# A change to a kernel

A Trainium2 kernel in Tile. Each change is traced through the code before it is run; then its result is given, and at the end why.

## The inputs

From the reference program:

~~~python
D_MODEL = 1024
BATCH = 1
SEQ = 2048
DEPTH = 1
D_MIX = D_MODEL
HEAD_DIM = 64
A_WIDTH = D_MIX // 4
A_BLOCKS = A_WIDTH // HEAD_DIM
A_BLOCK = HEAD_DIM
CONV_W = 4
LRU_C = 8.0
B_WIDTH = 3 * D_MIX // 8
B_HEADS = B_WIDTH // HEAD_DIM
B_DK = HEAD_DIM
B_DV = HEAD_DIM
B_FDIM = B_HEADS * B_DK
CHUNK = 64
C_WIDTH = D_MIX - A_WIDTH - B_WIDTH
C_HEADS = C_WIDTH // HEAD_DIM
C_HEAD = HEAD_DIM
C_LORA_W = 64
C_LORA_A = 64
C_LORA_G = 128
C_COLS = 3 * C_WIDTH + C_LORA_W + C_LORA_A + C_LORA_G
P_SIZES = (A_WIDTH, A_WIDTH, B_FDIM, B_FDIM, B_WIDTH, B_WIDTH, C_COLS)
P_WIDTH = 2 * A_WIDTH + 2 * B_FDIM + 2 * B_WIDTH + C_COLS
D_FF = -(-8 * D_MODEL // (3 * 256)) * 256
NORM_EPS = 1e-6
GN_EPS = 64e-5
kernel_name = 'hybrid_rglru_hgrn2_rwkv7_block'
_first_inputs = setup_inputs
_narrow_inputs = setup_inputs
~~~

The reference program's inputs, by name, type and shape:

~~~text
x: float32 [1, 2048, 1024]
c: float32 [1, 1024]
norm1_g: float32 [1, 1024]
norm2_g: float32 [1, 1024]
ada_w: float32 [1, 1024, 6144]
ada_b: float32 [1, 6144]
w_in: float32 [1, 1024, 3456]
conv_w: float32 [1, 4, 256]
conv_b: float32 [1, 256]
rg_w: float32 [1, 4, 64, 64]
rg_b: float32 [1, 256]
ig_w: float32 [1, 4, 64, 64]
ig_b: float32 [1, 256]
lru_lam: float32 [1, 256]
hgrn_lb: float32 [1, 384]
rwkv_mu: float32 [1, 1408]
rwkv_w0: float32 [1, 384]
rwkv_w_up: float32 [1, 64, 384]
rwkv_a0: float32 [1, 384]
rwkv_a_up: float32 [1, 64, 384]
rwkv_g_up: float32 [1, 128, 384]
rwkv_k_k: float32 [1, 384]
rwkv_k_a: float32 [1, 384]
rwkv_r_k: float32 [1, 6, 64]
rwkv_lnx_w: float32 [1, 384]
rwkv_lnx_b: float32 [1, 384]
mix_beta: float32 [1, 1024]
w_out: float32 [1, 1024, 1024]
ffn_w_gate: float32 [1, 1024, 2816]
ffn_w_up: float32 [1, 1024, 2816]
ffn_w_down: float32 [1, 2816, 1024]
final_g: float32 [1024]
~~~

## The kernel

This version passes the check below.

~~~python
from contextlib import contextmanager
import numpy as np
import concourse.bass as bass
import concourse.tile as tile
from concourse import mybir
from concourse._compat import with_exitstack
F = mybir.dt.float32
R = mybir.dt.float32r
I8 = mybir.dt.int8
AF = mybir.ActivationFunctionType
OP = mybir.AluOpType
PSUM = bass.MemoryType.PSUM
T = 2048
D = 1024
FF = 2816
TB = 512
KC = D // 128
NB = T // TB
NF = FF // 128
NIN = 27
NCH = TB // 64
NG = TB // 128
EPS = 1e-6
GN_EPS = 64e-5
DEC = 0.6065306597126334
PCOLS = {}
IN_ORDER = (25, 26, 19, 16, 22, 7, 4, 10, 13, 0, 2, 20, 17, 23, 8, 5, 11, 14, 1, 3, 21, 18, 24, 9, 6, 12, 15)
def _param_cols():
    n = 0
    for name, k in (("c", 8), ("n1", 8), ("n2", 8), ("ada_b", 48), ("conv_w", 8), ("conv_b", 2), ("rg_b", 2),
                    ("ig_b", 2), ("lam", 2), ("lb", 3), ("mu", 11), ("w0", 3), ("a0", 3), ("k_k", 3), ("k_a", 3),
                    ("r_k", 3), ("lnx_w", 3), ("lnx_b", 3), ("beta", 8), ("final_g", 8)):
        PCOLS[name] = (n, n + k)
        n += k
    return n
NPAR = _param_cols()
@with_exitstack
def hybrid_kernel(ctx, tc, x, par, ada_w, w_in, rgw, igw, w_up, a_up, g_up, w_out,
                  w_gate, w_upf, w_down, cst, msk, out):
    nc = tc.nc
    V, A, G, PE, SP = nc.vector, nc.scalar, nc.gpsimd, nc.tensor, nc.sync
    cp = ctx.enter_context(tc.tile_pool(name="cp", bufs=1))
    dp = ctx.enter_context(tc.tile_pool(name="dp", bufs=1))
    mp = ctx.enter_context(tc.tile_pool(name="mp", bufs=1))
    pp = ctx.enter_context(tc.tile_pool(name="pp", bufs=1, space=PSUM))
    clock = {"feed": 0, "mix": 1000000, "dense": 2000000}
    @contextmanager
    def level(name):
        outer = tc.cur_priority
        tc.cur_priority = clock[name]
        yield
        clock[name] = tc.cur_priority
        tc.cur_priority = outer
    def act(o, i, f=AF.Copy, **k):
        return A.activation(o, i, f, **k)
    def stt(o, a, s, b, op0, op1):
        return V.scalar_tensor_tensor(o, a, s, b, op0=op0, op1=op1)
    def ts(o, a, s1, s2, op0, op1):
        return V.tensor_scalar(o, a, s1, s2, op0=op0, op1=op1)
    NBUF = {"tr": 10, "th": 8}
    def tile_of(tag, dt=F):
        return mp.tile([128, 520], dt, name=tag, bufs=NBUF[tag])
    def tr_():
        return tile_of("tr")[:, 0:TB]
    def tr65_():
        return tile_of("tr").rearrange("p (c t) -> p c t", t=65)
    def th_():
        return tile_of("th")[:, 0:TB]
    def bank(tag, bufs):
        return pp.tile([128, 512], F, name=tag, bufs=bufs)
    def pm_():
        return bank("pm", 2)
    def ph_():
        return bank("ph", 2)
    def xs_():
        return dp.tile([128, TB], F, name="xs", bufs=11)
    def parts_():
        return dp.tile([128, TB], R, name="hh", bufs=16), dp.tile([128, TB], R, name="hl", bufs=16)
    P = cp.tile([128, NPAR], F, name="P")
    SP.dma_start(P, par)
    def pc(name, i=0):
        a, b = PCOLS[name]
        assert a + i < b
        return P[:, a + i:a + i + 1]
    def pcs(name):
        a, b = PCOLS[name]
        return P[:, a:b]
    C = mp.tile([128, 384 + 520], F, name="C")
    SP.dma_start(C, cst[:, 128:])
    ident = C[:, 0:128]
    cen = C[:, 128:256]
    gmask = C[:, 256:384]
    d0 = C[:, 384:904]
    M = mp.tile([128, 6, 64], I8, name="M")
    def raw_w(src):
        w = dp.tile([128, TB], F, name="wr", bufs=3)
        SP.dma_start(w[:, :src.shape[1]], src)
        return w
    V.tensor_copy(M.rearrange("p l t -> p (l t)"), raw_w(msk)[:, 0:384])
    cs = cp.tile([128, 8], F, name="cs")
    act(cs, pcs("c"), AF.Sigmoid)
    V.tensor_mul(cs, cs, pcs("c"))
    ab = PCOLS["ada_b"][0]
    Q = cp.tile([128, 80], F, name="Q")
    A1, B1 = Q[:, 64:72], Q[:, 72:80]
    aones = cp.tile([128, 128], R, name="aones")
    V.memset(aones.bitcast(F), 1.0)
    bones = cp.tile([128, 128], R, name="bones")
    V.tensor_copy(bones, raw_w(cst[:, 0:128])[:, 0:128])
    ones = cp.tile([128, 128], F, name="ones")
    V.memset(ones, 1.0)
    epsc = cp.tile([128, 3], F, name="epsc")
    V.memset(epsc[:, 0:1], EPS)
    V.memset(epsc[:, 1:2], GN_EPS)
    V.memset(epsc[:, 2:3], 1e-12)
    eps_n, eps_g, eps_k = epsc[:, 0:1], epsc[:, 1:2], epsc[:, 2:3]
    Q2 = cp.tile([128, 32], F, name="Q2")
    omu, nkk, oka, lb, olb = Q[:, 0:11], Q[:, 11:14], Q[:, 14:17], Q[:, 17:20], Q[:, 20:23]
    sp, nsp8, sp8 = Q[:, 24:26], Q[:, 26:28], Q[:, 28:30]
    s1, s2, s3 = Q[:, 32:35], Q[:, 35:38], Q[:, 38:41]
    A2, B2, G1, G2 = Q2[:, 0:8], Q2[:, 8:16], Q2[:, 16:24], Q2[:, 24:32]
    ts(omu, pcs("mu"), -1.0, 1.0, OP.mult, OP.add)
    ts(nkk, pcs("k_k"), -1.0, None, OP.mult, OP.bypass)
    ts(oka, pcs("k_a"), -1.0, 1.0, OP.mult, OP.add)
    V.tensor_sub(s1, pcs("lb"), pcs("lb"))
    act(s1, s1, AF.Exp)
    V.reciprocal(s2, s1)
    V.tensor_mul(s1, s1, s2)
    V.tensor_sub(lb, s1, s1)
    ts(olb, lb, -1.0, 1.0, OP.mult, OP.add)
    act(s1[:, 0:2], pcs("lam"), AF.Abs)
    act(s1[:, 0:2], s1[:, 0:2], AF.Exp, scale=-1.0)
    ts(s2[:, 0:2], s1[:, 0:2], 1.0, None, OP.add, OP.bypass)
    act(s3[:, 0:2], s2[:, 0:2], AF.Ln)
    ts(s2[:, 0:2], s2[:, 0:2], -1.0, None, OP.add, OP.bypass)
    ts(sp, s2[:, 0:2], 0.0, None, OP.is_equal, OP.bypass)
    V.tensor_add(s2[:, 0:2], s2[:, 0:2], sp)
    V.tensor_add(s3[:, 0:2], s3[:, 0:2], sp)
    V.reciprocal(s2[:, 0:2], s2[:, 0:2])
    V.tensor_mul(s3[:, 0:2], s3[:, 0:2], s2[:, 0:2])
    V.tensor_mul(s3[:, 0:2], s3[:, 0:2], s1[:, 0:2])
    ts(s2[:, 0:2], pcs("lam"), -1.0, 0.0, OP.mult, OP.max)
    V.tensor_add(sp, s2[:, 0:2], s3[:, 0:2])
    ts(nsp8, sp, -8.0, None, OP.mult, OP.bypass)
    ts(sp8, sp, 8.0, None, OP.mult, OP.bypass)
    wau = mp.tile([128, 384], F, name="wau")
    SP.dma_start(wau[0:64], w_up)
    SP.dma_start(wau[64:128], a_up)
    gup = mp.tile([128, 384], F, name="gup")
    SP.dma_start(gup, g_up)
    rgt = mp.tile([128, 2, 128], F, name="rgt")
    igt = mp.tile([128, 2, 128], F, name="igt")
    for j in range(2):
        SP.dma_start(rgt[:, j, :], rgw[j])
        SP.dma_start(igt[:, j, :], igw[j])
    ADA = {0: B1, 1: A1, 2: G1, 3: B2, 4: A2, 5: G2}
    def ada_tile(w, part, half, k):
        c = part * D + half * 512
        SP.dma_start(w, ada_w[k * 128:(k + 1) * 128, c:c + 512])
    def ada_products(p, w, k, start):
        for j in range(4):
            PE.matmul(p[:, j:j + 1], w[:, j * 128:(j + 1) * 128], cs[:, k:k + 1], start=(start and j == 0), stop=False,
                      skip_group_check=True)
    def ada_scale(part):
        if part in (1, 4):
            dst = ADA[part]
            stt(dst, dst, 1.0, pcs("n1" if part == 1 else "n2"), OP.add, OP.mult)
    def ada_first(part):
        p = ph_()
        for half in range(2):
            for k in range(KC):
                w = tile_of(("tr", "th")[k % 2])[:, 0:TB]
                ada_tile(w, part, half, k)
                ada_products(p[:, half * 4:half * 4 + 4], w, k, half == 0 and k == 0)
        o = ab + part * 8
        V.tensor_add(ADA[part], p[:, 0:8], P[:, o:o + 8])
        ada_scale(part)
    def ada_rest():
        for part in range(2, 6):
            dst, o = ADA[part], ab + part * 8
            for half in range(2):
                h = slice(half * 4, half * 4 + 4)
                with level("feed"):
                    acc = xs_()
                for k in range(KC):
                    with level("feed"):
                        w = dp.tile([128, TB], F, name="wr", bufs=3)
                        ada_tile(w, part, half, k)
                        if k:
                            stt(acc, w, cs[:, k:k + 1], acc, OP.mult, OP.add)
                        else:
                            ts(acc, w, cs[:, k:k + 1], None, OP.mult, OP.bypass)
                    yield
                with level("feed"):
                    p = bank("pd", 2)
                    for j in range(4):
                        PE.matmul(p[:, j:j + 1], acc[:, j * 128:(j + 1) * 128], ones[:, 0:1], start=(j == 0), stop=False,
                                  skip_group_check=True)
                    V.tensor_add(dst[:, h], p[:, 0:4], P[:, o:o + 8][:, h])
            with level("feed"):
                ada_scale(part)
    def split(src, hi, lo):
        act(hi, src)
        G.tensor_sub(lo, src, hi.bitcast(F))
    def split_v(src, hi, lo):
        act(hi, src)
        V.tensor_sub(lo, src, hi.bitcast(F))
    def load_w(src, fn):
        ws = []
        with level("feed"):
            for c in range(0, src.shape[1], TB):
                n = min(TB, src.shape[1] - c)
                w = raw_w(src[:, c:c + n])
                hi = dp.tile([128, TB], R, name="wh", bufs=4)
                lo = dp.tile([128, TB], R, name="wl", bufs=4)
                fn(w[:, :n], hi[:, :n], lo[:, :n])
                ws.append((hi, lo))
        return ws
    def project(h, ws):
        p = bank("pd", 2)
        n, tot = 0, 3 * len(h)
        with level("dense"):
            for k, (hh, hl) in enumerate(h):
                wh, wl = ws[k // 4]
                c = slice((k % 4) * 128, (k % 4 + 1) * 128)
                for a, b in ((wh, hh), (wh, hl), (wl, hh)):
                    PE.matmul(p, a[:, c], b, start=(n == 0), stop=(n == tot - 1))
                    n += 1
        return p
    def blocksum(src, p, tag):
        hi = tile_of(tag, R)[:, 0:TB]
        lo = tile_of(tag, R)[:, 0:TB]
        split_v(src, hi, lo)
        PE.matmul(p, bones, hi, start=True, stop=False)
        PE.matmul(p, bones, lo, start=False, stop=True)
        return p
    def rsqrt_of(r, p, scale, eps):
        act(r, p, AF.Ln, scale=scale, bias=eps)
        act(r, r, AF.Exp, scale=-0.5)
        return r
    def square_sum(s, t):
        q = xs_()
        act(q, t, AF.Square)
        if s is None:
            return q
        V.tensor_add(s, s, q)
        return s
    def rstd_of(s):
        hi, lo = parts_()
        split_v(s, hi, lo)
        p = bank("pd", 2)
        PE.matmul(p, aones, hi, start=True, stop=False)
        PE.matmul(p, aones, lo, start=False, stop=True)
        r = dp.tile([128, TB], F, name="rstd", bufs=2)
        return rsqrt_of(r, p, 1.0 / D, eps_n)
    def load_x(src, b, k):
        t = xs_()
        SP.dma_start(t, src[k, :, b * TB:(b + 1) * TB])
        return t
    def make_h(xt, rs, gain, shift, keep):
        hs = []
        for k in range(KC):
            t = xs_() if keep else xt[k]
            V.tensor_mul(t, xt[k], rs)
            act(t, t, AF.Identity, scale=gain[:, k:k + 1], bias=shift[:, k:k + 1])
            h = parts_()
            split(t, *h)
            hs.append(h)
        return hs
    pcar = cp.tile([128, 11], F, name="pcar")
    V.memset(pcar, 0.0)
    Hc = cp.tile([128, 3, 64], F, name="Hc")
    V.memset(Hc, 0.0)
    pd = tc.dram_tile([NIN, 128, T], F, name="pd")
    yd = tc.dram_tile([KC, 128, T], F, name="yd")
    def load_p(t, c, b):
        SP.dma_start(t, pd[c, :, b * TB:(b + 1) * TB])
        return t
    def shifted(b, i, t):
        p = tile_of("tr")
        V.tensor_copy(p[:, 7:8], pcar[:, i:i + 1])
        load_p(p[:, 8:520], 16 + i, b)
        V.tensor_copy(pcar[:, i:i + 1], p[:, 519:520])
        act(t, p[:, 8:520], AF.Copy, scale=omu[:, i:i + 1])
        stt(t, p[:, 7:519], pc("mu", i), t, OP.mult, OP.add)
        return t
    def lora(b):
        t1 = mp.tile([128, TB], F, name="l1", bufs=1)
        shifted(b, 9, t1)
        act(t1[0:64], t1[0:64], AF.Tanh)
        t2 = mp.tile([128, TB], F, name="l2", bufs=1)
        shifted(b, 10, t2)
        act(t2, t2, AF.Sigmoid)
        return t1, t2
    HD = ((slice(0, 64), slice(64, 128)), (slice(64, 128), slice(0, 64)))
    def after(i, j):
        tc.add_manual_dep(i.ins, j.ins.name,
                          mybir.DependencyInfo(mybir.DependencyClass.NoSync, mybir.DependencyReason.DATA),
                          reason="a whole-array product between two row tiles")
    def c64(t):
        return t.rearrange("p (c t) -> p c t", t=64)
    def rwkv(b, pr, lr):
        cols = slice(pr * 128, (pr + 1) * 128)
        l1, l2 = lr
        k = shifted(b, 3 + pr, tr_())
        pz = pm_()
        PE.matmul(pz, wau[0:64, cols], l1[0:64], start=True, stop=True)
        sc = tr65_()
        V.memset(sc[:, :, 0:1], 0.0)
        act(sc[:, :, 1:65], c64(pz), AF.Sigmoid, bias=pc("w0", pr))
        pz = pm_()
        PE.matmul(pz, wau[64:128, cols], l1[64:128], start=True, stop=True)
        a = tr_()
        act(a, pz, AF.Sigmoid, bias=pc("a0", pr))
        cum = tr65_()
        V.tensor_tensor_scan(cum.rearrange("p c t -> p (c t)"), d0, sc.rearrange("p c t -> p (c t)"), 0.0,
                             op0=OP.mult, op1=OP.add)
        E = tr65_()
        act(E, cum, AF.Exp, scale=-DEC)
        Ei = tr_()
        act(c64(Ei), cum[:, :, 1:65], AF.Exp, scale=DEC)
        sq = tr_()
        act(sq, k, AF.Square, scale=pc("k_k", pr))
        rn = rsqrt_of(sq, blocksum(sq, pm_(), "tr"), 1.0, eps_k)
        kap = tr_()
        stt(kap, k, nkk[:, pr:pr + 1], rn, OP.mult, OP.mult)
        KG = mp.tile([128, 2, NCH, 128], F, name="KG", bufs=1)
        BK = mp.tile([128, NCH, 128], F, name="BK", bufs=1)
        GB = mp.tile([128, NCH, 128], F, name="GB", bufs=1)
        VS = mp.tile([128, 2, NCH, 64], F, name="VS", bufs=1)
        for e in range(2):
            s, o = HD[e]
            V.tensor_mul(KG[s, e, :, 0:64], c64(kap)[s], E[s, :, 0:64])
        stt(kap, kap, -1.0, a, OP.mult, OP.mult)
        for e in range(2):
            s, o = HD[e]
            V.tensor_mul(BK[s, :, e * 64:e * 64 + 64], c64(kap)[s], c64(Ei)[s])
        ts(a, a, pc("k_a", pr), oka[:, pr:pr + 1], OP.mult, OP.add)
        V.tensor_mul(k, k, a)
        for e in range(2):
            s, o = HD[e]
            V.tensor_mul(BK[s, :, 64 - e * 64:128 - e * 64], c64(k)[s], c64(Ei)[s])
        r = shifted(b, pr, tr_())
        for e in range(2):
            s, o = HD[e]
            V.tensor_mul(KG[s, e, :, 64:128], c64(r)[s], E[s, :, 1:65])
        we = mp.tile([128, NCH], F, name="we", bufs=2)
        V.tensor_copy(we, E[:, :, 64])
        stt(r, r, pc("r_k", pr), k, OP.mult, OP.mult)
        v = shifted(b, 6 + pr, tr_())
        pb = blocksum(r, pm_(), "tr")
        p = pm_()
        for g in range(NG):
            PE.matmul(p[:, g * 128:(g + 1) * 128], v[:, g * 128:(g + 1) * 128], cen, start=True, stop=True)
        p4 = p.rearrange("p (g v) -> p g v", v=128)
        for e in range(2):
            s, o = HD[e]
            for par in range(2):
                src = p4[par * 64:par * 64 + 64, :, e * 64:e * 64 + 64]
                if e:
                    V.tensor_copy(VS[o, e, par:NCH:2, :], src)
                else:
                    act(VS[o, e, par:NCH:2, :], src)
        bonus = v
        V.tensor_mul(bonus, v, pb)
        for q in range(0, NCH, 4):
            for e in range(2):
                s, o = HD[e]
                p = pm_()
                for c in range(q, q + 4):
                    PE.matmul(p[:, (c - q) * 128:(c - q + 1) * 128], BK[s, c, :], KG[s, e, c, :], start=True, stop=True)
                pv = p.rearrange("p (c t) -> p c t", t=128)
                V.tensor_mul(GB[s, q:q + 4, :], pv[s], gmask[s, None, :].to_broadcast([64, 4, 128]))
                V.tensor_mul(KG[o, e, q:q + 4, :], pv[o], gmask[o, None, :].to_broadcast([64, 4, 128]))
        for q in range(0, NCH, 4):
            p = pm_()
            for c in range(q, q + 4):
                PE.transpose(p[:, (c - q) * 128:(c - q + 1) * 128], BK[:, c, :], ident)
            act(BK[:, q:q + 4, :], p.rearrange("p (c t) -> p c t", t=128))
        nd = tc.dram_tile([128, NCH, 64], F, name=f"nd{b}_{pr}")
        SP.dma_start(nd, GB[:, :, 0:64])
        NL = mp.tile([32, 32, 32], F, name="NL", bufs=1)
        for blk in range(4):
            b2 = blk % 2
            SP.dma_start(NL[blk * NCH:(blk + 1) * NCH],
                         nd[32 * blk:32 * blk + 32, :, 32 * b2:32 * b2 + 32].rearrange("j c i -> c j i"))
        V.memset(NL.rearrange("p a b -> p (a b)")[:, 0:1024:33], 1.0)
        for j in range(1, 31):
            n = 31 - j
            tmp = mp.tile([32, 240], F, name="ftmp", bufs=1)
            tv = tmp[:, :n * j].rearrange("p (c i) -> p c i", i=n)
            V.tensor_mul(tv, NL[:, 0:j, j:j + 1].to_broadcast([32, j, n]),
                         NL[:, j:j + 1, j + 1:32].to_broadcast([32, j, n]))
            V.tensor_add(NL[:, 0:j, j + 1:32], NL[:, 0:j, j + 1:32], tv)
        xd = tc.dram_tile([32, 32, 32], F, name=f"xd{b}_{pr}")
        SP.dma_start(xd, NL)
        for blk in range(4):
            b2 = blk % 2
            SP.dma_start(GB[32 * blk:32 * blk + 32, :, 32 * b2:32 * b2 + 32],
                         xd[blk * NCH:(blk + 1) * NCH].rearrange("l c i -> c l i"))
        XT = tr_().rearrange("p (two c t) -> p two c t", two=2, t=32)
        X1, TTt = XT[:, 0], XT[:, 1]
        for e in range(2):
            lo, up = slice(64 * e, 64 * e + 32), slice(64 * e + 32, 64 * e + 64)
            for c in range(NCH):
                V.transpose(X1[lo, c, :], GB[lo, c, 0:32])
            p = pm_()
            pv = p.rearrange("p (c t) -> p c t", t=64)
            for c in range(NCH):
                PE.matmul(pv[up, c, 0:32], GB[lo, c, 32:64], X1[lo, c, :], start=True, stop=True)
            V.tensor_copy(TTt[up], pv[up, :, 0:32])
            p = pm_()
            pv = p.rearrange("p (c t) -> p c t", t=64)
            for c in range(NCH):
                PE.matmul(pv[lo, c, 0:32], TTt[up, c, :], GB[up, c, 32:64], start=True, stop=True)
            V.tensor_copy(GB[lo, :, 32:64], pv[lo, :, 0:32])
        for e in range(2):
            s, o = HD[e]
            V.tensor_copy(VS[s, e, 0, :], Hc[s, pr, :])
        py = bank("py", 1)
        for c in range(NCH):
            pcn = pp.tile([128, 3, 64], F, name="pc", bufs=1)
            for e in range(2):
                s, o = HD[e]
                PE.matmul(pcn[s, 0, :], KG[:, e, c, 0:64], VS[:, e, c, :], start=True, stop=True)
            hw = mp.tile([128, 64], F, name="hw", bufs=2)
            w = we[:, c:c + 1]
            for e in range(2):
                s, o = HD[e]
                act(hw[s], VS[s, e, c, :], AF.Copy, scale=w[s])
            rs = mp.tile([128, 64], F, name="rs", bufs=2)
            V.tensor_copy(rs, pcn[:, 0, :])
            prev = None
            for e in range(2):
                s, o = HD[e]
                i1 = PE.matmul(pcn[s, 1, :], GB[s, c, 0:64], rs[s], start=True, stop=True)
                if prev is not None:
                    after(i1, prev)
                prev = PE.matmul(py[s, c * 64:c * 64 + 64], VS[:, e, c, :], KG[:, e, c, 64:128], start=(c == 0),
                                 stop=False, skip_group_check=True)
                after(prev, i1)
            V.tensor_copy(VS[0:64, 0, c, :], pcn[0:64, 1, :])
            V.tensor_copy(VS[64:128, 1, c, :], pcn[64:128, 1, :])
            last = None
            for e in range(2):
                s, o = HD[e]
                i1 = PE.matmul(py[s, c * 64:c * 64 + 64], VS[s, e, c, :], GB[s, c, 64:128], start=False, stop=True,
                               skip_group_check=True)
                i2 = PE.matmul(pcn[s, 2, :], BK[:, c, e * 64:e * 64 + 64], VS[:, e, c, :], start=True, stop=True)
                after(i2, i1)
                if last is not None:
                    after(i1, last)
                last = i2
            for e in range(2):
                s, o = HD[e]
                dst = VS[s, e, c + 1, :] if c + 1 < NCH else Hc[s, pr, :]
                stt(dst, pcn[s, 2, :], w[s], hw[s], OP.mult, OP.add)
        y = tr_()
        act(y, py)
        sq = tr_()
        act(sq, y, AF.Square)
        rn = rsqrt_of(sq, blocksum(sq, pm_(), "tr"), 1.0 / 64, eps_g)
        V.tensor_mul(y, y, rn)
        ts(y, y, pc("lnx_w", pr), pc("lnx_b", pr), OP.mult, OP.add)
        V.tensor_add(y, y, bonus)
        pg = pm_()
        PE.matmul(pg, gup[:, cols], l2, start=True, stop=True)
        stt(y, pg, pc("beta", 5 + pr), y, OP.mult, OP.mult)
        SP.dma_start(yd[5 + pr, :, b * TB:(b + 1) * TB], y)
    Sc = cp.tile([128, 3, 64], F, name="Sc")
    V.memset(Sc, 0.0)
    def hgrn(b, pr):
        p = load_p(th_(), 7 + pr, b)
        f = th_()
        act(f, p, AF.Sigmoid)
        k = th_()
        act(k, p, AF.Sigmoid, scale=-1.0)
        ts(f, f, olb[:, pr:pr + 1], lb[:, pr:pr + 1], OP.mult, OP.add)
        ts(k, k, olb[:, pr:pr + 1], None, OP.mult, OP.bypass)
        p = load_p(th_(), 4 + pr, b)
        q = th_()
        stt(q, p, 0.125, f, OP.mult, OP.mult)
        qk = th_()
        stt(qk, p, 0.125, k, OP.mult, OP.mult)
        v = load_p(th_(), 10 + pr, b)
        pb = blocksum(qk, ph_(), "th")
        od = qk
        V.tensor_mul(od, v, pb)
        VS = mp.tile([128, 2, NCH, 64], F, name="VS2", bufs=1)
        AQ = mp.tile([128, 2, NCH, 64], F, name="AQ", bufs=1)
        p = ph_()
        for g in range(NG):
            PE.transpose(p[:, g * 128:(g + 1) * 128], v[:, g * 128:(g + 1) * 128], ident)
        p4 = p.rearrange("p (g v) -> p g v", v=128)
        for e in range(2):
            s, o = HD[e]
            for par in range(2):
                act(VS[o, e, par:NCH:2, :], p4[par * 64:par * 64 + 64, :, e * 64:e * 64 + 64])
        dl = th_()
        dv, off = f, 0
        for l in range(6):
            for e in range(2):
                s, o = HD[e]
                p = ph_()
                for c in range(NCH):
                    cc = slice(c * 64, c * 64 + 64)
                    PE.matmul(p[o, cc], k[s, cc], q[s, cc], start=True, stop=True)
                if l == 0:
                    V.memset(AQ[o, e], 0.0)
                V.copy_predicated(AQ[o, e], M[o, None, l, :].to_broadcast([64, NCH, 64]), c64(p)[o])
            w = 1 << l
            nb = TB // (2 * w)
            qv = q.rearrange("p (n two w) -> p n two w", two=2, w=w)
            kv = k.rearrange("p (n two w) -> p n two w", two=2, w=w)
            ev = dv.rearrange("p (n two) -> p n two", two=2)
            V.tensor_mul(qv[:, :, 1, :], qv[:, :, 1, :], ev[:, :, 0:1].to_broadcast([128, nb, w]))
            G.tensor_mul(kv[:, :, 0, :], kv[:, :, 0, :], ev[:, :, 1:2].to_broadcast([128, nb, w]))
            nd = dl[:, off:off + nb]
            G.tensor_mul(nd, ev[:, :, 0], ev[:, :, 1])
            dv, off = nd, off + nb
        for e in range(2):
            s, o = HD[e]
            act(AQ[s, e], c64(q)[s])
        KT = c64(th_())
        p = ph_()
        for g in range(NG):
            PE.transpose(p[:, g * 128:(g + 1) * 128], k[:, g * 128:(g + 1) * 128], ident)
        p4 = p.rearrange("p (g v) -> p g v", v=128)
        for e in range(2):
            s, o = HD[e]
            for par in range(2):
                act(KT[o, par:NCH:2, :], p4[par * 64:par * 64 + 64, :, e * 64:e * 64 + 64])
        for e in range(2):
            s, o = HD[e]
            p = ph_()
            for c in range(NCH):
                PE.matmul(p[s, c * 64:c * 64 + 64], KT[o, c, :], VS[o, e, c, :], start=True, stop=True)
            V.tensor_copy(VS[s, e, 0, :], Sc[s, pr, :])
            for c in range(NCH):
                dst = VS[s, e, c + 1, :] if c + 1 < NCH else Sc[s, pr, :]
                stt(dst, VS[s, e, c, :], dv[s, c:c + 1], p[s, c * 64:c * 64 + 64], OP.mult, OP.add)
        po = ph_()
        for e in range(2):
            s, o = HD[e]
            for c in range(NCH):
                PE.matmul(po[s, c * 64:c * 64 + 64], VS[:, e, c, :], AQ[:, e, c, :], start=True, stop=True)
        V.tensor_add(od, od, po)
        sq = th_()
        act(sq, od, AF.Square)
        rn = rsqrt_of(sq, blocksum(sq, ph_(), "th"), 1.0 / 64, eps_n)
        V.tensor_mul(od, od, rn)
        p = load_p(th_(), 13 + pr, b)
        sg = th_()
        act(sg, p, AF.Sigmoid)
        V.tensor_mul(sg, p, sg)
        stt(od, od, pc("beta", 2 + pr), sg, OP.mult, OP.mult)
        SP.dma_start(yd[2 + pr, :, b * TB:(b + 1) * TB], od)
    ccar = cp.tile([128, 2, 3], F, name="ccar")
    V.memset(ccar, 0.0)
    hcar = cp.tile([128, 2], F, name="hcar")
    V.memset(hcar, 0.0)
    def rglru(b, j):
        up = tile_of("th")
        V.tensor_copy(up[:, 5:8], ccar[:, j, :])
        load_p(up[:, 8:520], j, b)
        V.tensor_copy(ccar[:, j, :], up[:, 517:520])
        up = up[:, 5:520]
        u = th_()
        ts(u, up[:, 0:TB], pc("conv_w", j), pc("conv_b", j), OP.mult, OP.add)
        for i in range(1, 4):
            stt(u, up[:, i:i + TB], pc("conv_w", 2 * i + j), u, OP.mult, OP.add)
        p = ph_()
        PE.matmul(p, rgt[:, j, :], u, start=True, stop=True)
        r = th_()
        act(r, p, AF.Sigmoid, bias=pc("rg_b", j))
        p = ph_()
        PE.matmul(p, igt[:, j, :], u, start=True, stop=True)
        i_ = th_()
        act(i_, p, AF.Sigmoid, bias=pc("ig_b", j))
        V.tensor_mul(u, u, i_)
        th = i_
        act(th, r, AF.Tanh, scale=sp8[:, j:j + 1])
        a = th_()
        act(a, r, AF.Exp, scale=nsp8[:, j:j + 1])
        act(r, a, AF.Square)
        stt(th, r, 1.0, th, OP.add, OP.mult)
        act(th, th, AF.Sqrt)
        if b == 0:
            V.memset(th[:, 0:1], 1.0)
        V.tensor_mul(u, u, th)
        y = th_()
        V.tensor_tensor_scan(y, a, u, hcar[:, j:j + 1], op0=OP.mult, op1=OP.add)
        V.tensor_copy(hcar[:, j:j + 1], y[:, TB - 1:TB])
        p = load_p(th_(), 2 + j, b)
        g = th_()
        act(g, p, AF.Square)
        ts(g, g, 0.044715, 1.0, OP.mult, OP.add)
        V.tensor_mul(g, p, g)
        act(g, g, AF.Sigmoid, scale=1.5957691216057308)
        V.tensor_mul(g, p, g)
        V.tensor_mul(y, y, g)
        sq = th_()
        act(sq, y, AF.Square)
        rn = rsqrt_of(sq, blocksum(sq, ph_(), "th"), 1.0 / 64, eps_n)
        stt(y, y, pc("beta", j), rn, OP.mult, OP.mult)
        SP.dma_start(yd[j, :, b * TB:(b + 1) * TB], y)
    def norm1(b):
        xt, s = [], None
        for k in range(KC):
            xt.append(load_x(x, b, k))
            s = square_sum(s, xt[-1])
        return make_h(xt, rstd_of(s), A1, B1, False)
    def w_in_products(bs, hs, extra):
        for n, c in enumerate(IN_ORDER):
            ws = load_w(w_in[c], split)
            for i, b in enumerate(bs):
                p = project(hs[i], ws)
                with level("feed"):
                    t = xs_()
                    if (n + i) % 2:
                        act(t, p)
                    else:
                        V.tensor_copy(t, p)
                    SP.dma_start(pd[c, :, b * TB:(b + 1) * TB], t)
                next(extra, None)
    def mixers(b):
        with level("mix"):
            lr = lora(b)
            rwkv(b, 0, lr)
            hgrn(b, 0)
            rglru(b, 0)
            rwkv(b, 1, lr)
            hgrn(b, 1)
            rglru(b, 1)
            rwkv(b, 2, lr)
            hgrn(b, 2)
    def load_y(b):
        ys = []
        for k in range(KC):
            t = load_x(yd, b, k)
            y = parts_()
            split(t, *y)
            ys.append(y)
        return ys
    def w_out_products(b, ys):
        x1, s = [], None
        for d in range(KC):
            ws = load_w(w_out[d], split_v)
            t = load_x(x, b, d)
            p = project(ys, ws)
            stt(t, p, G1[:, d:d + 1], t, OP.mult, OP.add)
            s = square_sum(s, t)
            x1.append(t)
        return x1, rstd_of(s)
    def ffn_up(h, f):
        p = project(h, load_w(w_gate[f], split_v))
        t = xs_()
        act(t, p, AF.Silu)
        p = project(h, load_w(w_upf[f], split_v))
        V.tensor_mul(t, p, t)
        g = parts_()
        split(t, *g)
        return g
    def ffn(b, x1, rs):
        h = make_h(x1, rs, A2, B2, True)
        gs, s, ys = [], None, None
        for f0 in range(0, NF, 4):
            n = min(4, NF - f0)
            while len(gs) < min(f0 + n + (2 if f0 + n + 2 >= NF else 1), NF):
                gs.append(ffn_up(h, len(gs)))
            if len(gs) == NF and ys is None and b + 1 < NB:
                ys = load_y(b + 1)
            for d in range(KC):
                p = project(gs[f0:f0 + n], load_w(w_down[d][:, f0 * 128:(f0 + n) * 128], split_v))
                stt(x1[d], p, G2[:, d:d + 1], x1[d], OP.mult, OP.add)
                if f0 + n == NF:
                    s = square_sum(s, x1[d])
        rs = rstd_of(s)
        for d in range(KC):
            stt(x1[d], x1[d], pc("final_g", d), rs, OP.mult, OP.mult)
            SP.dma_start(out[d, :, b * TB:(b + 1) * TB], x1[d])
        return ys
    with level("feed"):
        ada_first(1)
        ada_first(0)
    extra = ada_rest()
    for b0 in range(0, NB, 2):
        bs = range(b0, min(b0 + 2, NB))
        with level("feed"):
            hs = [norm1(b) for b in bs]
        w_in_products(bs, hs, extra)
    for _ in extra:
        pass
    mixers(0)
    ys = load_y(0)
    for b in range(NB):
        if b + 1 < NB:
            mixers(b + 1)
        with level("feed"):
            ys = ffn(b, *w_out_products(b, ys))
def _arrays(inputs):
    f = {k: np.asarray(v) for k, v in inputs.items()}
    cols = {"c": f["c"], "n1": f["norm1_g"], "n2": f["norm2_g"], "ada_b": f["ada_b"], "conv_w": f["conv_w"],
            "conv_b": f["conv_b"], "rg_b": f["rg_b"], "ig_b": f["ig_b"], "lam": f["lru_lam"], "lb": f["hgrn_lb"],
            "mu": f["rwkv_mu"], "w0": f["rwkv_w0"], "a0": f["rwkv_a0"], "k_k": f["rwkv_k_k"], "k_a": f["rwkv_k_a"],
            "r_k": f["rwkv_r_k"], "lnx_w": f["rwkv_lnx_w"], "lnx_b": f["rwkv_lnx_b"], "beta": f["mix_beta"],
            "final_g": f["final_g"]}
    par = np.concatenate([cols[n].reshape(-1, 128) for n in PCOLS], axis=0).T
    def chunks(w):
        k, n = w.shape
        return w.reshape(k // 128, 128, n // 128, 128).transpose(2, 1, 0, 3).reshape(n // 128, 128, k)
    def diag(w):
        o = np.zeros((2, 128, 128), w.dtype)
        for j in range(2):
            o[j, :64, :64] = w[2 * j]
            o[j, 64:, 64:] = w[2 * j + 1]
        return o
    cst = np.zeros((128, 512 + 520), np.float32)
    i = np.arange(128)
    same = (i[:, None] // 64 == i[None, :] // 64).astype(np.float32)
    cst[:, 128:256] = np.eye(128)
    cst[:, 0:128] = same
    cst[:, 256:384] = np.eye(128) - same / 64
    s, t = (i % 64)[:, None], np.arange(64)[None, :]
    cst[:, 384:448] = s < t
    cst[:, 448:512] = s <= t
    cst[:, 512:] = (np.arange(520) % 65 != 0)[None, :]
    msk = np.stack([((s < t) & (((s ^ t) >> l) == 1)) for l in range(6)], axis=1).reshape(128, 384).astype(np.float32)
    a = {"x": f["x"][0].T.reshape(KC, 128, T), "par": par, "ada_w": f["ada_w"][0],
         "w_in": chunks(f["w_in"][0]), "rgw": diag(f["rg_w"][0]), "igw": diag(f["ig_w"][0]),
         "w_up": f["rwkv_w_up"][0], "a_up": f["rwkv_a_up"][0], "g_up": f["rwkv_g_up"][0], "w_out": chunks(f["w_out"][0]),
         "w_gate": chunks(f["ffn_w_gate"][0]), "w_upf": chunks(f["ffn_w_up"][0]), "w_down": chunks(f["ffn_w_down"][0]),
         "cst": cst, "msk": msk}
    return {k: np.ascontiguousarray(v) for k, v in a.items()}
def kernel(**inputs):
    import concourse.bacc as bacc
    from concourse.bass_utils import run_bass_kernel_spmd
    nc = bacc.Bacc("TRN2", target_bir_lowering=False, num_devices=1)
    arrays = {f"in_{k}": v for k, v in _arrays(inputs).items()}
    args = [nc.dram_tensor(k, v.shape, mybir.dt.from_np(v.dtype), kind="ExternalInput").ap()
            for k, v in arrays.items()]
    args.append(nc.dram_tensor("out", (KC, 128, T), F, kind="ExternalOutput").ap())
    with tile.TileContext(nc) as tc:
        hybrid_kernel(tc, *args)
    r = run_bass_kernel_spmd(nc, [arrays], core_ids=[0])
    return np.ascontiguousarray(r.results[0]["out"].reshape(D, T).T).reshape(1, T, D)
~~~

## The check

Each version is built for the chip and then run in the instruction-level simulator with its race detector on. The run must end, and the outputs must be finite and agree with the reference within bounds. A version can fail by a data race, a semaphore race, a deadlock, NaN or inf, wrong values, a read of memory that it has not written, or a refusal by the build. The simulator fills memory that was never written with NaN and refuses most reads of bytes that still belong to an earlier tile. Tile gives a tile its slot at its first write; tiles of one tag take their slots in the order in which the code first writes them, while other ready work may be reordered; a deadlock over slots is found when the kernel is built.

## Change 1, to the kernel above

~~~diff
--- before.py
+++ after.py
@@ -157,26 +157,26 @@
     def ada_tile(w, part, half, k):
         c = part * D + half * 512
         SP.dma_start(w, ada_w[k * 128:(k + 1) * 128, c:c + 512])
-    def ada_products(p, w, k, start):
-        for j in range(4):
-            PE.matmul(p[:, j:j + 1], w[:, j * 128:(j + 1) * 128], cs[:, k:k + 1], start=(start and j == 0), stop=False,
-                      skip_group_check=True)
     def ada_scale(part):
         if part in (1, 4):
             dst = ADA[part]
             stt(dst, dst, 1.0, pcs("n1" if part == 1 else "n2"), OP.add, OP.mult)
-    def ada_first(part):
+    def ada_pe(part):
         p = ph_()
         for half in range(2):
             for k in range(KC):
-                w = tile_of(("tr", "th")[k % 2])[:, 0:TB]
+                w = tr_()
                 ada_tile(w, part, half, k)
-                ada_products(p[:, half * 4:half * 4 + 4], w, k, half == 0 and k == 0)
+                for j in range(4):
+                    c = half * 4 + j
+                    PE.matmul(p[:, c:c + 1], w[:, j * 128:(j + 1) * 128], cs[:, k:k + 1],
+                              start=(k == 0 and c == 0), stop=False, skip_group_check=True)
+                yield
         o = ab + part * 8
         V.tensor_add(ADA[part], p[:, 0:8], P[:, o:o + 8])
         ada_scale(part)
-    def ada_rest():
-        for part in range(2, 6):
+    def ada_dve(parts, tile):
+        for part in parts:
             dst, o = ADA[part], ab + part * 8
             for half in range(2):
                 h = slice(half * 4, half * 4 + 4)
@@ -184,7 +184,7 @@
                     acc = xs_()
                 for k in range(KC):
                     with level("feed"):
-                        w = dp.tile([128, TB], F, name="wr", bufs=3)
+                        w = tile()
                         ada_tile(w, part, half, k)
                         if k:
                             stt(acc, w, cs[:, k:k + 1], acc, OP.mult, OP.add)
@@ -257,15 +257,20 @@
         t = xs_()
         SP.dma_start(t, src[k, :, b * TB:(b + 1) * TB])
         return t
-    def make_h(xt, rs, gain, shift, keep):
+    def x_stats(b):
+        s = None
+        for k in range(KC):
+            s = square_sum(s, load_x(x, b, k))
+        return rstd_of(s)
+    def make_h(xt, rs, gain, shift):
         hs = []
         for k in range(KC):
-            t = xs_() if keep else xt[k]
-            V.tensor_mul(t, xt[k], rs)
-            act(t, t, AF.Identity, scale=gain[:, k:k + 1], bias=shift[:, k:k + 1])
-            h = parts_()
-            split(t, *h)
-            hs.append(h)
+            t = xs_()
+            stt(t, xt(k), gain[:, k:k + 1], rs, OP.mult, OP.mult)
+            hi, lo = parts_()
+            act(hi, t, AF.Identity, bias=shift[:, k:k + 1])
+            stt(lo, t, shift[:, k:k + 1], hi.bitcast(F), OP.add, OP.subtract)
+            hs.append((hi, lo))
         return hs
     pcar = cp.tile([128, 11], F, name="pcar")
     V.memset(pcar, 0.0)
@@ -604,12 +609,8 @@
         rn = rsqrt_of(sq, blocksum(sq, ph_(), "th"), 1.0 / 64, eps_n)
         stt(y, y, pc("beta", j), rn, OP.mult, OP.mult)
         SP.dma_start(yd[j, :, b * TB:(b + 1) * TB], y)
-    def norm1(b):
-        xt, s = [], None
-        for k in range(KC):
-            xt.append(load_x(x, b, k))
-            s = square_sum(s, xt[-1])
-        return make_h(xt, rstd_of(s), A1, B1, False)
+    def norm1(b, rs):
+        return make_h(lambda k: load_x(x, b, k), rs, A1, B1)
     def w_in_products(bs, hs, extra):
         for n, c in enumerate(IN_ORDER):
             ws = load_w(w_in[c], split)
@@ -623,6 +624,10 @@
                         V.tensor_copy(t, p)
                     SP.dma_start(pd[c, :, b * TB:(b + 1) * TB], t)
                 next(extra, None)
+            if n == len(IN_ORDER) - 8:
+                with level("feed"):
+                    for b in range(bs[-1] + 1, min(bs[-1] + 3, NB)):
+                        RS[b] = x_stats(b)
     def mixers(b):
         with level("mix"):
             lr = lora(b)
@@ -662,7 +667,7 @@
         split(t, *g)
         return g
     def ffn(b, x1, rs):
-        h = make_h(x1, rs, A2, B2, True)
+        h = make_h(lambda k: x1[k], rs, A2, B2)
         gs, s, ys = [], None, None
         for f0 in range(0, NF, 4):
             n = min(4, NF - f0)
@@ -680,14 +685,17 @@
             stt(x1[d], x1[d], pc("final_g", d), rs, OP.mult, OP.mult)
             SP.dma_start(out[d, :, b * TB:(b + 1) * TB], x1[d])
         return ys
+    RS = {}
     with level("feed"):
-        ada_first(1)
-        ada_first(0)
-    extra = ada_rest()
+        for _ in zip(ada_pe(1), ada_dve((0,), th_)):
+            pass
+        for b in range(min(2, NB)):
+            RS[b] = x_stats(b)
+    extra = ada_dve(range(2, 6), lambda: dp.tile([128, TB], F, name="wr", bufs=3))
     for b0 in range(0, NB, 2):
         bs = range(b0, min(b0 + 2, NB))
         with level("feed"):
-            hs = [norm1(b) for b in bs]
+            hs = [norm1(b, RS.pop(b)) for b in bs]
         w_in_products(bs, hs, extra)
     for _ in extra:
         pass
~~~

### Trace

1. Hunks, in order.
 - `ada_products` is removed, and `ada_first` becomes the generator `ada_pe(part)`. It uses one `ph` bank and streams weights through tag `tr` (10 slots), with one `yield` per k.
 - `ada_rest` becomes `ada_dve(parts, tile)`. The weight tile comes from the callable; `acc` is in tag `xs` (11) and the small product in tag `pd` (2).
 - `x_stats(b)` is new: tag `xs`, then `rstd_of` (tags `hh`, `hl`, `pd`, `rstd`).
 - `make_h` loses `keep`. It takes a callable, folds the gain into `stt`, and adds the shift while splitting.
 - `norm1(b, rs)` reloads x.
 - `w_in_products` calls `x_stats` for the next pair at `n == len(IN_ORDER) - 8`.
 - `ffn` passes `lambda k: x1[k]`.
 - The driver adds `RS`, a `zip` of the two generators, two early `x_stats` calls, and `RS.pop(b)`.

2. `ada_pe(1)`. The trips are half 0 k 0..7 and half 1 k 0..7, so 16 yields. The only `start` is at k == 0 and c == 0. With half = 1, c = 4..7 and k = 0 there is no start. By the Trainium skill's PSUM page, the first-matmul flag clears the bits of the whole 2 KiB bank on the quadrants written, so columns 4..7 are overwritten at first write and accumulate afterwards. The order is in program order on TensorE. Closed by `start=(k == 0 and c == 0)`.

3. Does the `zip` let both generators finish? `zip(ada_pe(1), ada_dve((0,), th_))` advances `ada_pe` first. Calls 1..16 return a pair each. On call 9, `ada_dve` resumes after half 0 k = 7, runs the matmuls and `V.tensor_add(dst[:, h], ...)` for columns 0..3, then begins half 1. On call 16, `ada_dve` stops at the yield after half 1 k = 7. On call 17, `ada_pe` resumes, does its `V.tensor_add(ADA[part], p[:, 0:8], ...)` and `ada_scale(1)`, and raises StopIteration. `zip` ends there without advancing `ada_dve`. The tail for half 1 is therefore never traced.
 `ADA[0]` is `B1 = Q[:, 72:80]`, so `Q[:, 76:80]` gets no writer. Other writes to `Q` end at column 40, and part 1 goes to `A1 = Q[:, 64:72]`. The read is `act(hi, t, AF.Identity, bias=shift[:, k:k + 1])` for k = 4..7: never-written bytes, NaN in the simulator. This fault is certain if the run gets as far as the simulator.

4. Nested `level("feed")` inside the driver's `level("feed")`: the inner one starts from `clock["feed"]`, and the outer one overwrites the clock on exit. That alters priorities only; data dependencies remain tracked. No fault follows from it.

5. New operands. `stt(t, xt(k), gain[:, k:k + 1], rs, OP.mult, OP.mult)` has two SBUF tensors and a `[128,1]` scalar, all starting at partition 0. `stt(lo, t, shift..., hi.bitcast(F), OP.add, OP.subtract)` gives (t + shift) - hi, the low part, again at partition 0. Both are legal on VectorE. In `ffn`, x1 holds 8 `xs` slots and `t` adds one at a time, within 11. The name `RS` is bound before `w_in_products` is called.

6. Early `x_stats(0)` and `x_stats(1)`: each holds `s`, a loaded x and a square, so three `xs` slots at most, besides one `acc`. `rstd` has 2 slots, for RS[0] and RS[1]. No `hh` tile is held by anything else at this point. These close.

7. `hs = [norm1(b, RS.pop(b)) for b in bs]` with bs = 0, 1. Each `make_h` calls `parts_()` 8 times, so 16 `hh` and 16 `hl` tiles are live, against `bufs=16` each. Every slot is in use. `project(hs[i], ws)` reads all eight pairs for every n in 0..26, so the last reader of `hs[0]` and of `hs[1]` is at n = 26.

8. What does `x_stats` need at n = 27 - 8 = 19? `range(bs[-1] + 1, min(bs[-1] + 3, NB))` is range(2, 4), so b = 2 and 3. `rstd_of(s)` begins `hi, lo = parts_()` and `split_v(s, hi, lo)`. This is the 17th `hh` tile. It can take a slot only after some `hs` tile is released, meaning after a product at n = 26.
 Waiting alone is no cycle, since n = 20..26 might proceed. The next line of `rstd_of` decides it: `p = bank("pd", 2)`, first written by `PE.matmul(p, aones, hi, start=True, stop=False)`, which reads the waiting `hi`.

9. The products at n = 20..26 also call `bank("pd", 2)` in `project`, and are later in the code. The statement of the check says tiles of one tag are first written in code order. So the `pd` tile of n = 20 cannot be first written before the `pd` tile of `x_stats(2)`. The chain is: `p` of `x_stats(2)` needs `hi`; `hi` needs an `hh` slot; the slot needs the n = 26 products; those need `pd` tiles ordered after `p`. The loop is closed. Two `pd` banks do not help, because the order, not the count, blocks.
 Could an `hh` slot free earlier? Old pair tiles live until n = 26 and the tag has no 17th slot. The `if` is inside the `for n` loop, after the block loop of n = 19, so seven n values remain. No escape is seen.

10. Remaining places. `rstd` at n = 19: RS[0] and RS[1] have been consumed by `make_h`, so both slots are free. `xs` has two `s` tiles waiting plus an `acc`, out of 11, so it adds no cycle. In the second pair, range(4, 4) is empty.

11. Weighing. Two faults are certain on every schedule: the unwritten `Q[:, 76:80]`, seen only when the simulator reads it, and the slot cycle among `hh` and `pd`, found when the kernel is built. The build comes first, so the forecast is a deadlock at the call to `x_stats` for block 2. Should the scheduler get past it, the unwritten half of `B1` would fail the run.

Verdict before the run: it deadlocks (chance of passing: 2 in 100).

### Result

The version deadlocked.

~~~text
DeadlockException: Deadlock detected!
Tile wr_2281 (needed by I-2282, InstDMACopy from kernel.py::159) is waiting for a slot of tag 'wr' (without tag= or offset=, a tile's tag is its name) of pool 'dp' (bufs=3); all of that tag's slots are held by wr_2176, wr_2207, wr_2250.
Tile AQ_7531 (needed by I-7551, InstMemset from kernel.py::514) is waiting for a slot of tag 'AQ' (without tag= or offset=, a tile's tag is its name) of pool 'mp' (bufs=1); all of that tag's slots are held by AQ_6738.
Tile hh_2070 (needed by I-2072, InstActivation from kernel.py::55) is waiting for a slot of tag 'hh' (without tag= or offset=, a tile's tag is its name) of pool 'dp' (bufs=16); all of that tag's slots are held by hh_398, hh_406, hh_414, hh_422, hh_430, hh_438, hh_446, hh_454, hh_462, hh_470, hh_478, hh_486, hh_494, hh_502, hh_510, hh_518.
If the tiles on a line above must be live at the same time, raise bufs= for their tag or give some of them another tag.
  line 751, in kernel: with tile.TileContext(nc) as tc:
~~~

## Trying a fix

Steps 7 to 9 found this: `hh_2070` is `x_stats(2)`'s `hi`, and the 16 holders, `hh_398` to `hh_518`, are `hs`. The repair must free `rstd_of` from `hh` and `hl`; short-lived `wh` and `wl` slots keep the statistics early. Step 3's untraced tail needs draining.

~~~diff
--- before.py
+++ after.py
@@ -247,5 +247,6 @@
         return s
     def rstd_of(s):
-        hi, lo = parts_()
+        hi = dp.tile([128, TB], R, name="wh", bufs=4)
+        lo = dp.tile([128, TB], R, name="wl", bufs=4)
         split_v(s, hi, lo)
         p = bank("pd", 2)
@@ -688,5 +689,8 @@
     RS = {}
     with level("feed"):
-        for _ in zip(ada_pe(1), ada_dve((0,), th_)):
+        shift_rows = ada_dve((0,), th_)
+        for _ in zip(ada_pe(1), shift_rows):
+            pass
+        for _ in shift_rows:
             pass
         for b in range(min(2, NB)):
~~~

At n = 19 the statistics wait only for `wh` and `wl` slots released by earlier products, so their `pd` tile no longer depends on n = 26. Two of four slots can hold the current weights and one a sum. Draining `shift_rows` writes `Q[:, 76:80]`. No space is added. The new risk is a cycle in which later weights queue behind a sum; the `xs` counts leave room, so passing is likely. Chance of passing: 88 in 100.

The patched version passed the check.

The run confirms that the build ends and the outputs agree; the patched version was not run on a chip. The patch cures the slot cycle; the drain was not tested alone. "wait only for `wh` and `wl` slots" is too narrow: `x_stats` also needs `xs` slots and a `pd` bank. Every `rstd_of` now shares weight slots, so weight loading ahead may wait. "The repair must free `rstd_of` from `hh` and `hl`" is too strong: by the code, calling `x_stats` after n = 26 would also break the slot cycle, giving up the early statistics; that was not run.

## Why change 1 failed

By the check's rule, tiles of one tag are first written in code order, so a tile must not wait for a release that needs a later tile of another tag it holds up. Before the change, `norm1` ran `rstd_of(s)` with at most 8 `hh` tiles of its own pair, after every product of the previous pair in the code. Second rule: `zip` stops at its first exhausted generator and leaves the other's tail untraced.

On a chip. The build stops while the instructions are being ordered, so no program exists and nothing reaches a chip.

On a chip. The build stops while the instructions are being ordered, so no program exists and nothing reaches a chip.

The trace in hindsight. Step 8 decided it, with step 9 closing the loop. The result settles step 8's slot wait. Step 9's `pd` order rests on the stated tag rule and is not named by the message; the patched version, which leaves that order alone and moves only the sums' parts to other tags, passes, in agreement with it. The second fault, of step 3, stands by the code, but its effect was not run, because the build stopped first. The patched version does not have it: a second loop over `shift_rows` runs the tail of `ada_dve`.

To carry over. When a computation is hoisted into a loop whose operands fill a tag, count live slots at the new place. Then check whether their release needs later work that takes, in first-write order, a tag the hoisted code also uses, or that reads its result.
